# A change to a kernel

A Trainium2 kernel in Tile for eight cores. Each change is traced through the code before it is run; then its result is given, and at the end why.

## The inputs

From the reference program:

~~~python
D_MODEL = 1024
BATCH = 1
SEQ = 1024
DEPTH = 2
N_HEADS = 16
N_KV_HEADS = 4
HEAD_DIM = 64
GROUP = N_HEADS // N_KV_HEADS
ATTN_WIDTH = N_HEADS * HEAD_DIM
KV_WIDTH = N_KV_HEADS * HEAD_DIM
WINDOW = 128
BLOCK = 128
ATTN_IN = 2 * ATTN_WIDTH + 2 * KV_WIDTH
POOL_WIDTH = D_MODEL
POOL_WINDOWS = (2, 4, 8, 16)
N_POOL_GROUPS = len(POOL_WINDOWS)
POOL_GC = POOL_WIDTH // N_POOL_GROUPS
POOL_IN = 2 * POOL_WIDTH
N_MIXERS = 2
N_A = (DEPTH + 1) // 2
N_B = DEPTH // 2
EPS = 1e-6
DEPTH_2 = 1
GRID_W = 64
N_META = 16
NA_HEADS = 8
NA_HEAD_DIM = 64
NA_WIDTH = NA_HEADS * NA_HEAD_DIM
NA_WIN_H = 8
NA_WIN_W = 16
HG_HEADS = 4
HG_DK = 128
HG_DV = 128
HG_KDIM = HG_HEADS * HG_DK
HG_VDIM = HG_HEADS * HG_DV
HG_CHUNK = 16
D_FF = 4 * D_MODEL
IN_SPLIT = (NA_WIDTH, NA_WIDTH, NA_WIDTH,
            HG_KDIM, HG_KDIM, HG_KDIM, HG_VDIM, HG_VDIM,
            D_MODEL, D_MODEL)
IN_COLS = sum(IN_SPLIT)
_drawn_inputs = setup_float32
def setup_float32(seed=0):
    out = dict(first_inputs(seed))
    for name, value in second_inputs(seed + 1).items():
        if name != "x":
            out[name + "_2"] = value
    return out
def setup_float32(seed=0):
    import zlib
    import numpy as np
    out = dict(_drawn_inputs(seed))
    spreads = {}
    factors = {'attn_sinks': 8.0, 'hg_norm_2': 3.246, 'na_rpb_2': 8.0, 'hg_lb_logits_2': 3.477}
    for name, (base, spread) in spreads.items():
        noise = np.random.default_rng([zlib.crc32(name.encode()), seed]).standard_normal(out[name].shape)
        drawn = base * np.exp(spread * noise) if base else spread * noise
        out[name] = __import__('jax').numpy.asarray(drawn.astype(out[name].dtype))
    for name, factor in factors.items():
        out[name] = (out[name] * factor).astype(out[name].dtype)
    return out
def setup_inputs():
    return {k: jnp.asarray(v).astype(jnp.bfloat16) for k, v in setup_float32(0).items()}
~~~

## The kernel

This version passes the check below. Parts that the changes do not touch are left out, as marked.

~~~python
import ml_dtypes
import numpy as np
import concourse.bass as bass
import concourse.tile as tile
from concourse import mybir
from concourse.kernels.custom_comms.mesh import (
    tile_mesh_allgather_device,
    tile_mesh_alltoall_device,
)
BF = mybir.dt.bfloat16
F32 = mybir.dt.float32
U16 = mybir.dt.uint16
ACT = mybir.ActivationFunctionType
ALU = mybir.AluOpType
AX = mybir.AxisListType
G = [list(range(8))]
EPS = 1e-6
NEG = -1e30
NRING = 10
T2 = 17
T4 = 9
LEVELS = (1, 2, 4, 8, 16, 32, 64)
def input_shard_spec():
    return {}
# ... lines 25 to 40 left out
        for gi, w in enumerate((2, 4, 8, 16)):
# ... lines 42 to 69 left out
        same = (i // (2 * h)) == (j // (2 * h))
# ... lines 71 to 75 left out
def kernel(tc, ins, outs):
    nc = tc.nc
    v, s, pe, gp, sy = nc.vector, nc.scalar, nc.tensor, nc.gpsimd, nc.sync
    C = {k: nc.inline_tensor(a, name="cst_" + k) for k, a in _consts().items()}
    pid = nc.partition_id()
    lo, hi = slice(0, 64), slice(64, 128)
    import contextlib
    with contextlib.ExitStack() as ctx:
        P = lambda name, bufs: ctx.enter_context(tc.sbuf_pool(name=name, bufs=bufs))
# ... lines 85 to 90 left out
        dpool = ctx.enter_context(tc.tile_pool(name="dram", bufs=1, space=bass.MemoryType.DRAM))
        ctx.enter_context(nc.allow_non_contiguous_dma(reason="per-core columns and small tables"))
        ctx.enter_context(tc.manual_schedule())
        def mm_bank():
            return psum.tile([128, 512], F32, name="mm", tag="mm")
        def tr_bank():
            return psumt.tile([128, 1024], BF, name="tr", tag="tr")
        def t2(name, shape=(128, 8, 128), dt=BF):
            return ap.tile(list(shape), dt, name=name, tag="t2", bufs=T2)
        def t4(name, shape=(128, 1024), dt=F32):
            return ap.tile(list(shape), dt, name=name, tag="t4", bufs=T4)
        def wtile():
            return wp.tile([128, 8, 512], BF, name="w", tag="w")
        def kpn(src, p=128):
            return src.rearrange("(k p) n -> p k n", p=p)
        def wload(src, c0, n=512):
            t = wtile()
            sy.dma_start(out=t[:, :, :n], in_=kpn(src[:, c0 : c0 + n]))
            return t
        X = ins["x"][0]
# ... lines 111 to 113 left out
        ident = cp.tile([128, 128], BF, name="ident")
        s.dma_start(out=ident[:], in_=C["ident"][:])
        zt = ap.tile([23, 64], BF, name="zt")
        gp.memset(zt[:], 0.0)
        s.dma_start(out=zt[4:19, 17:48], in_=ins["na_rpb_2"][0, bass.ds(pid, 1)].rearrange("o a b -> (o a) b"))
        rows = cp.tile([44, 128], BF, name="rows")
        s.dma_start(out=rows[0:16], in_=ins["norm_g"][:].rearrange("i (k p) -> (i k) p", p=128))
        swa = cp.tile([128, 512], BF, name="swa")
# ... lines 122 to 125 left out
        mhalf = cp.tile([128, 4], F32, name="mhalf")
        gp.memset(mhalf[:], -0.5)
        CT = dpool.tile([3, 16, 23, 32], BF, name="CT")
        def row_load(i, vec):
            n = 4 if i == 5 else 8
            sy.dma_start(out=rows[8 * i : 8 * i + n], in_=vec.rearrange("(k p) -> k p", p=128))
        W1 = ins["attn_w_in"][0]
        W2 = ins["pool_w_in"][0]
        WI = ins["w_in_2"][0]
        w_kv = wload(W1, 1024)
        sink = cp.tile([128, 16], BF, name="sink")
# ... lines 137 to 144 left out
        bands = cp.tile([128, 4, 128], BF, name="bands")
        sy.dma_start(out=bands[:], in_=C["bands"][bass.ds(pid, 1)].rearrange("o p g n -> (o p) g n"))
        halo = cp.tile([128, 4, 16], BF, name="halo")
# ... lines 148 to 151 left out
        lbl = ap.tile([128, 2], BF, name="lbl")
# ... lines 153 to 160 left out
        fg = cp.tile([128, 1024], BF, name="fg")
        sy.dma_start(out=fg[:], in_=ins["final_g"][:].partition_broadcast(128))
        w_o2 = [wload(ins["pool_w_out"][0], 0), wload(ins["pool_w_out"][0], 512)]
        nab = cp.tile([128, 6, 384], BF, name="nab")
        def bias_rows(hh):
            for rl in range(8):
                d0 = 4 + rl - 4 * hh
                gp.dma_start(
                    out=nab[rl * 16 : rl * 16 + 16, hh * 3 : hh * 3 + 3, :].rearrange("p c (a b) -> p c a b", a=12),
                    in_=CT[:, :, d0 : d0 + 12, :].rearrange("c p a b -> p c a b"),
                )
        gT = cp.tile([128, 44], F32, name="gT")
        gcol = {}
        def put_gcol(r0, r1, names):
            tb = tr_bank()
            pe.transpose(tb[:, 0:r1], rows[0:r1], ident[0:r1, 0:r1])
            v.tensor_copy(gT[:, r0:r1], tb[:, r0:r1])
            for i, name in enumerate(names):
                gcol[name] = gT[:, r0 + 8 * i : r0 + 8 * i + (4 if name == "hg" else 8)]
        def sq(parts, n=128, eng="s"):
            ss = sp.tile([128, 2], F32, name="ss", tag="ss", bufs=4)
            for i, a in enumerate(parts):
                junk = sp.tile([128, 1024], BF, name="junk", tag="junk", bufs=1)
                w = a.shape[-1]
                if eng == "s":
                    s.activation(junk[:n, 0:w], a, ACT.Square, scale=1.0 / 32, accum_out=ss[:n, i : i + 1])
                else:
                    v.scalar_tensor_tensor(junk[:n, 0:w], a, 1.0 / 1024, a, ALU.mult, ALU.mult, accum_out=ss[:n, i : i + 1])
            return ss
        def rstd(ss, n=128, parts=2):
            if parts == 1:
                v.tensor_scalar(ss[:n, 0:1], ss[:n, 0:1], EPS, None, ALU.add)
            else:
                v.tensor_scalar(ss[:n, 0:1], ss[:n, 0:1], ss[:n, 1:2], EPS, ALU.add, ALU.add)
            if parts == 3:
                v.tensor_tensor(ss[:n, 0:1], ss[:n, 0:1], ss[:n, 2:3], ALU.add)
            r = sp.tile([128, 1], F32, name="r", tag="r", bufs=4)
            gp.tensor_tensor(r[:n], ss[:n, 0:1], mhalf[:n, 0:1], ALU.pow)
            return r
        halves = [slice(0, 512), slice(512, 1024)]
        def to_T(src, r, gname, out3, n=128, split=True):
            h = scaled(src, r, n, split)
            transposed(h, gname, out3, n)
        def scaled(src, r, n=128, split=True):
            h = sp.tile([128, 1024], BF, name="h", tag="h", bufs=2)
            v.tensor_scalar(h[:n, halves[0]], src[:, halves[0]], r[:n], None, ALU.mult)
            if split:
                s.activation(h[:n, halves[1]], src[:, halves[1]], ACT.Copy, scale=r[:n])
            else:
                v.tensor_scalar(h[:n, halves[1]], src[:, halves[1]], r[:n], None, ALU.mult)
            return h
        def transposed(h, gname, out3, n=128):
            tbs = [tr_bank(), tr_bank()]
            for k in range(8):
                pe.transpose(tbs[k // 4][:, (k % 4) * n : (k % 4) * n + n], h[:n, k * 128 : (k + 1) * 128], ident[:n, :n])
            for i in range(2 if n < 128 else 1):
                v.tensor_tensor(
                    out3[:, 4 * i : 4 * i + 4], tbs[i][:, 0 : 4 * n].rearrange("p (k n) -> p k n", k=4),
                    gcol[gname][:, 4 * i : 4 * i + 4, None].to_broadcast([128, 4, n]), ALU.mult,
                )
            if n == 128:
                for k in range(4):
                    s.activation(out3[:, 4 + k], tbs[1][:, k * n : k * n + n], ACT.Copy, scale=gcol[gname][:, 4 + k : 5 + k])
        def silu2(dst, src, n=512):
            th = sp.tile([128, 512], F32, name="th", tag="th", bufs=2)
            s.activation(th[:, :n], src, ACT.Tanh, scale=0.5)
            v.scalar_tensor_tensor(dst, th[:, :n], 1.0, src, ALU.add, ALU.mult)
# ... lines 228 to 242 left out
        kTs = [ap.tile([128, 2, 256], BF, name=f"kT{i}", tag="t2", bufs=T2) for i in range(2)]
# ... lines 244 to 258 left out
        flat = lambda t: t.rearrange("p j n -> p (j n)")
        def proj_T(w, hx):
            b = mm_bank()
            for j in range(4):
                for k in range(8):
                    pe.matmul(b[:, j * 128 : j * 128 + 128], w[:, k, j * 128 : j * 128 + 128], hx[:, k, :], start=k == 0, stop=k == 7)
            return b
        hO = hT[:, :, 128:256]
        def q_evac(c, b):
            s.activation(flat(qT[:, 4 * c : 4 * c + 4, :]), b[:], ACT.Copy, scale=0.125)
        nsink = cp.tile([128, 16], F32, name="nsink")
        v.tensor_scalar(nsink[:], sink[:], -1.0, None, ALU.mult)
        st = {}
        def att_m(u):
            c, two = divmod(u, 2)
            ll = slice(64 * two, 64 * two + 64)
            nm = sp.tile([128, 4], F32, name="nm", tag="nm")
# ... lines 276 to 289 left out
            es = sp.tile([128, 4], F32, name="es", tag="es")
            v.tensor_tensor(es[:], nm[:], hs, ALU.subtract)
            st[u] = banks, nm, es
        def att_e(u):
            banks, nm, es = st[u]
            pr = sp.tile([128, 4, 256], BF, name="pr", tag="pr", bufs=2)
            den = sp.tile([128, 4], F32, name="den", tag="den")
            for i in range(4):
                s.activation(pr[:, i], banks[i // 2][:, (i % 2) * 256 : (i % 2) * 256 + 256], ACT.Exp, bias=nm[:, i : i + 1], accum_out=den[:, i : i + 1])
            s.activation(es[:], es[:], ACT.Exp)
            st[u] = pr, den, es
        def att_n(u):
            pr, den, es = st[u]
            v.tensor_tensor(den[:], den[:], es[:], ALU.add)
            rd = sp.tile([128, 4], F32, name="rd", tag="rd")
            v.reciprocal(rd[:], den[:])
            for j in range(4):
                v.tensor_scalar(pr[:, j], pr[:, j], rd[:, j : j + 1], None, ALU.mult)
        def att_t(u):
            pr = st[u][0]
            tb = tr_bank()
            for j in range(4):
                for b in range(2):
                    pe.transpose(tb[:, (2 * j + b) * 128 : (2 * j + b) * 128 + 128], pr[:, j, b * 128 : b * 128 + 128], ident[:])
            pts = sp.tile([128, 1024], BF, name="pts", tag="pts", bufs=2)
            v.tensor_copy(pts[:], tb[:])
            st[u] = pts
# ... lines 317 to 330 left out
        def att_y(c):
            v.scalar_tensor_tensor(flat(yT[:, 4 * c : 4 * c + 4, :]), st["ob"][:], 0.5, flat(szT[:, 4 * c : 4 * c + 4, :]), ALU.mult, ALU.mult)
# ... lines 333 to 359 left out
        PC = [(0, slice(0, 512)), (1, slice(512, 768)), (1, slice(768, 1024))]
        def cols_mm(xT, w, ks, banks, i):
            n, cs = PC[i]
            o = slice(cs.start - 512 * n, cs.stop - 512 * n)
            for k in ks:
                pe.matmul(banks[i][:, o], xT[:, k, :], w[n][:, k, o], start=k == 0, stop=k == 7)
            return i, cs, banks[i][:, o]
        def first_half(xT, w):
            banks = [mm_bank() for _ in PC]
            for i in range(3):
                cols_mm(xT, w, range(4), banks, i)
            return banks
        def second_half(xT, w, banks):
            for i in range(3):
                yield cols_mm(xT, w, range(4, 8), banks, i)
        def square(src, dst):
            junk = sp.tile([128, 1024], BF, name="junk", tag="junk", bufs=1)
            s.activation(junk[:, 0 : src.shape[-1]], src, ACT.Square, scale=1.0 / 32, accum_out=dst)
# ... lines 378 to 385 left out
        ss_x1 = sp.tile([128, 4], F32, name="ss_x1", tag="ss1")
        for i, cs, b in second_half(yT, w_o1, x1_banks):
# ... lines 388 to 392 left out
        lb = ap.tile([128, 4], F32, name="lb")
# ... lines 394 to 407 left out
        amT = ap.tile([128, 8, 16], BF, name="amT")
# ... lines 409 to 413 left out
        def after(d, trigger):
            tc.add_manual_dep(
                d.ins, trigger.ins.name,
                mybir.DependencyInfo(mybir.DependencyClass.Sync, mybir.DependencyReason.DATA),
                reason="the gather goes first",
            )
        wtp = ap.tile([128, 8, 768], BF, name="wtp", tag="t12", bufs=1)
# ... lines 421 to 434 left out
        jrev = cp.tile([128, 128], BF, name="jrev")
        sy.dma_start(out=jrev[:], in_=C["jrev"][:])
        lvl = cp.tile([128, 11, 32], U16, name="lvl")
        sy.dma_start(out=lvl[:], in_=C["lvl"][:])
        nfg = cp.tile([128, 1024], BF, name="nfg")
# ... lines 440 to 443 left out
        for c in range(2):
            spz = t2("spz", (128, 4, 128))
            zb = proj_T(w_pz[c], h1T)
            if c == 0:
# ... lines 448 to 454 left out
                hh16 = sp.tile([128, 8, 16], F32, name="hh16", tag="hh16", bufs=1)
# ... lines 456 to 458 left out
            silu2(flat(spz[:]), zb[:])
            gp_ps = gcol["ps"][:, 4 * c : 4 * c + 4, None].to_broadcast([128, 4, 128])
            v.tensor_tensor(szs[:, 4 * c : 4 * c + 4], spz[:], gp_ps, ALU.mult)
        for ct in range(8):
            pe.matmul(hb8[:, ct], uh[:, ct * 128 : ct * 128 + 128], halo[:, ct // 2, :], start=True, stop=True)
        v.tensor_tensor(pT[:, :, 0:16], hb8, hh16[:], ALU.add)
        y2T = t2("y2T")
        for c in range(2):
            b = mm_bank()
            for j in range(4):
                g, m = (4 * c + j) // 2, (4 * c + j) % 2
                for k in range(2):
                    pe.matmul(b[:, j * 128 : j * 128 + 128], w_mix[:, 2 * g + k, m * 128 : m * 128 + 128], pT[:, 2 * g + k, :], start=k == 0, stop=k == 1)
            v.scalar_tensor_tensor(flat(y2T[:, 4 * c : 4 * c + 4, :]), b[:], 0.5, flat(szs[:, 4 * c : 4 * c + 4, :]), ALU.mult, ALU.mult)
        x2_banks = [mm_bank() for _ in PC]
        x2, y2 = t4("x2"), t4("y2")
        ss1 = sp.tile([128, 4], F32, name="ss1", tag="ss1")
        ss2 = sp.tile([128, 4], F32, name="ss2", tag="ss2")
        for i in range(3):
            _, cs, b = cols_mm(y2T, w_o2, range(8), x2_banks, i)
            v.tensor_tensor(x2[:, cs], b, x1[:, cs], ALU.add)
            v.tensor_tensor(y2[:, cs], x2[:, cs], fg[:, cs], ALU.mult)
            square(x2[:, cs], ss1[:, i : i + 1])
            square(y2[:, cs], ss2[:, i : i + 1])
        v.tensor_scalar(ss1[:, 0:1], ss1[:, 0:1], ss1[:, 1:2], EPS, ALU.add, ALU.add)
        v.tensor_tensor(ss2[:, 0:1], ss2[:, 0:1], ss2[:, 1:2], ALU.add)
        v.tensor_tensor(ss1[:, 0:1], ss1[:, 0:1], ss1[:, 2:3], ALU.add)
        v.tensor_scalar(ss2[:, 0:1], ss1[:, 0:1], EPS, ss2[:, 0:1], ALU.mult, ALU.add)
        v.tensor_tensor(ss2[:, 0:1], ss2[:, 0:1], ss2[:, 2:3], ALU.add)
        ra = sp.tile([128, 1], F32, name="ra", tag="ra")
        gp.tensor_tensor(ra[:], ss2[:, 0:1], mhalf[:, 0:1], ALU.pow)
        rx = sp.tile([128, 1], F32, name="rx", tag="rx")
        gp.tensor_tensor(rx[:], ss1[:, 0:1], mhalf[:, 0:1], ALU.pow)
        aT = t2("aT")
        to_T(y2[:], ra, "nx", aT[:])
        aTp = [t4(f"aT{i}", (128, 8, 2, 128), BF) for i in range(4)]
        with tc.collective(replica_groups=G, shared_outs=[a[:] for a in aTp], sems=4) as cc:
            for i in range(4):
                cc.remote_dma_broadcast_einops(aTp[i][:], aT[:, 2 * i : 2 * i + 2, :], remote_sem=cc.sems[i], repeat="R p k t -> S p R k t")
            trig = cc.last_trigger
            for i in range(4):
                cc.wait_inc(cc.sems[i], 16, acquire=[aTp[i][:]])
        x3 = t4("x3")
        v.tensor_scalar(x3[:], y2[:], rx[:], None, ALU.mult)
        sgT = t2("sgT", (128, 4, 128))
        silu2(flat(sgT[:]), proj_T(w_g, aT)[:])
        sgh = t2("sgh", (128, 4, 128))
        v.scalar_tensor_tensor(sgh[:], sgT[:], 0.5, gcol["hg"][:, :, None].to_broadcast([128, 4, 128]), ALU.mult, ALU.mult)
        NT = 1040
        u_ = t4("u_", (128, NT))
        nak = t2("nak", (64, NT))
        ivm = ap.tile([16, 128], BF, name="ivm")
        nvm = ap.tile([16, 64], BF, name="nvm")
        b = mm_bank()
        for t in range(2):
            for k in range(8):
                pe.matmul(b[:, t * 16 : t * 16 + 16], wtp[:, k, t * 128 : t * 128 + 128], amT[:, k, :], start=k == 0, stop=k == 7)
        v.tensor_copy(nak[:, 0:16], b[hi, 0:16])
        s.activation(u_[:, 0:16], b[:, 16:32], ACT.Tanh, scale=0.5)
        b = mm_bank()
        for k in range(8):
            pe.matmul(b[0:16, 0:192], amT[:, k, :], wtp[:, k, 320:512], start=k == 0, stop=k == 7)
        v.tensor_copy(nvm[:], b[0:16, 0:64])
        v.tensor_copy(ivm[:], b[0:16, 64:192])
        v.tensor_tensor(nab[:], nab[:], namv, ALU.add)
        first = []
        def wload2(out, src):
            h = out.shape[1] // 2
            d = sy.dma_start(out=out[:, 0:h], in_=src[:, 0:h])
            sy.dma_start(out=out[:, h:], in_=src[:, h:])
            if not first:
                after(d, trig)
                first.append(d)
        def full(src, c0):
            t = wtile()
            wload2(t[:], kpn(src[:, c0 : c0 + 512]))
            return t
        rows4 = lambda t: t[:].rearrange("p a b -> p (a b)").rearrange("p (k n) -> p k n", k=4)
# ... lines 537 to 539 left out
        for n in range(2):
            t = wtile()
            wload2(t[0:64], kpn(ins["w_na_out_2"][0][:, 512 * n : 512 * n + 512], 64))
            w_na.append(t)
        w_ow = [full(ins["w_o_2"][0], 512 * n) for n in range(2)]
        w_up = [full(ins["w_up_2"][0], 512 * n) for n in range(8)]
        w_dn = []
        for n in range(8):
            t = wtile()
            wload2(rows4(t), kpn(ins["w_down_2"][0][512 * n : 512 * n + 512, :]))
            w_dn.append(t)
        naq, qq, iv = t2("naq", (64, 1024)), t2("qq", (128, 1024)), t2("iv")
        def tp(m0, half):
            b = mm_bank()
            for k in range(8):
                pe.matmul(b[:], wtp[:, k, m0 : m0 + 128], aTp[k // 2][:, 4 * half : 4 * half + 4, k % 2, :], start=k == 0, stop=k == 7)
            return b
        F, Sx, Px = t4("F", (128, NT)), t4("Sx", (128, NT)), t4("Px", (128, NT))
        kk = t2("kk", (128, 1024))
        W0 = (0, 8, 24, 32)
        nvw = t4("nvw", (128, 4, 4, 4, 32), BF)
        lb_, c_, lbc, nc_ = (lb[:, i : i + 1] for i in range(4))
        gp.memset(Sx[hi, 0:16], 0.0)
        gp.memset(Px[lo, 0:16], 0.0)
        bz, bq = [mm_bank(), mm_bank()], [mm_bank()]
        for kp in range(4):
            for b, m0, half in ((bz[0], 128, 0), (bz[1], 128, 1), (bq[0], 256, 0)):
                for k in (2 * kp, 2 * kp + 1):
                    pe.matmul(b[:], wtp[:, k, m0 : m0 + 128], aTp[kp][:, 4 * half : 4 * half + 4, k % 2, :], start=k == 0, stop=k == 7)
        for half in range(2):
            s.activation(u_[:, 16 + 512 * half : 528 + 512 * half], bz[half][:], ACT.Tanh, scale=0.5)
        bq.append(tp(256, 1))
        ths = []
        for half in range(2):
            th = sp.tile([128, 512], F32, name="th", tag="th", bufs=2)
            s.activation(th[lo], bq[half][lo, :], ACT.Tanh, scale=0.5)
            ths.append(th)
            if half == 0:
                s.activation(Px[hi], u_[hi], ACT.Identity, scale=lb[hi, 3:4], bias=lb[hi, 1:2])
        tots = {1: F}
        def tot_of(h):
            n0 = 0 if h <= 8 else 16
            tot = tots[h]
            tv = tot[:, n0 // h :].rearrange("p (b two) -> p b two", two=2) if h > 1 else tot[:].rearrange("p (b two) -> p b two", two=2)
            return tv
        def next_tot(h):
            tv = tot_of(h)
            nb = tv.shape[1]
            nt = ap.tile([128, nb], F32, name=f"tot{h}")
            v.tensor_tensor(nt[:, :, None], tv[:, :, 0:1], tv[:, :, 1:2], ALU.mult)
            tots[2 * h] = nt
        v.tensor_scalar(F[:], u_[:], lb[:, 1:2], lb[:, 2:3], ALU.mult, ALU.add)
        v.tensor_scalar(Sx[lo], u_[lo], lb[lo, 3:4], lb[lo, 1:2], ALU.mult, ALU.add)
        for half in range(2):
            cs = halves[half]
            v.scalar_tensor_tensor(qq[lo, cs], ths[half][lo], 1.0, bq[half][lo, :], ALU.add, ALU.mult)
            if half:
                v.scalar_tensor_tensor(qq[hi, cs], ths[half][lo], 1.0, bq[half][lo, :], ALU.add, ALU.mult)
            else:
                gp.tensor_copy(qq[hi, cs], qq[lo, cs])
                next_tot(1)
            gp.tensor_tensor(Px[lo, 16 + 512 * half : 528 + 512 * half], qq[lo, cs], F[lo, 16 + 512 * half : 528 + 512 * half], ALU.mult)
        v.tensor_tensor(Sx[hi, 16:], qq[hi], F[hi, 16:], ALU.mult)
        s.copy(kk[lo], Sx[lo, 16:])
        s.copy(kk[hi], Px[hi, 16:])
        q3 = qq[:].rearrange("p (c t) -> p c t", c=8)
        k3 = kk[:].rearrange("p (c t) -> p c t", c=8)
        def nv_windows(half):
            b3 = bq[half][hi, :].rearrange("p (a r c) -> p a r c", r=4, c=64)
            for g in range(4):
                s.copy(nvw[hi, 2 * half : 2 * half + 2, g], b3[:, :, :, W0[g] : W0[g] + 32])
        def qk(half):
            cs = halves[half]
            b = tp(0, half)
            s.activation(
                naq[:, cs].rearrange("p (g r c) -> p r g c", g=4, r=8),
                b[lo, :].rearrange("p (r g c) -> p r g c", g=4, r=8), ACT.Copy, scale=0.125,
            )
            s.copy(nak[:, 16 + 512 * half : 528 + 512 * half], b[hi, :])
        def ivs(half):
            b = mm_bank()
            for j in range(4):
                for k in range(8):
                    pe.matmul(b[:, j * 128 : j * 128 + 128], aTp[k // 2][:, 4 * half + j, k % 2, :], wtp[:, k, 384:512], start=k == 0, stop=k == 7)
            s.copy(flat(iv[:, 4 * half : 4 * half + 4, :]), b[:])
        At, KsT, Qin = t2("At"), t2("KsT"), t2("Qin")
        Ac = ap.tile([128, 8, 32], BF, name="Ac", tag="t1", bufs=1)
        kmT = ap.tile([64, 16], BF, name="kmT")
        lev = {}
        def level(h):
            n0 = 0 if h <= 8 else 16
            nb = (NT - n0) // (2 * h)
            fl = lambda t: t[:, n0:].rearrange("p (b two h) -> p b two h", two=2, h=h)
            T = t2(f"T{h}", (128, NT))
            v.tensor_copy(fl(T)[:, :, 0], fl(Sx)[:, :, 0])
            s.copy(fl(T)[:, :, 1], fl(Px)[:, :, 1])
            tv = tot_of(h)
            e1, e0 = (tv[:, :, t : t + 1].to_broadcast([128, nb, h]) for t in (1, 0))
            if h < 64:
                gp.tensor_tensor(fl(Px)[:, :, 1], fl(Px)[:, :, 1], e0, ALU.mult)
                v.tensor_tensor(fl(Sx)[:, :, 0], fl(Sx)[:, :, 0], e1, ALU.mult)
            else:
                f3 = lambda t: t.rearrange("p c (two h) -> p c two h", two=2)
                Ko, Qo = f3(KsT[:]), f3(Qin[:])
                gp.tensor_tensor(Qo[lo, :, 1], fl(Px)[lo, :, 1], e0[lo], ALU.mult)
                s.copy(Ko[lo, :, 1], fl(Sx)[lo, :, 1])
                s.copy(Ko[hi, :, 0], fl(Px)[hi, :, 0])
                v.tensor_tensor(Ko[lo, :, 0], fl(Sx)[lo, :, 0], e1[lo], ALU.mult)
                v.tensor_tensor(Ko[hi, :, 1], fl(Px)[hi, :, 1], e0[hi], ALU.mult)
            if h > 1:
                next_tot(h)
            if h == 8:
                v.tensor_copy(kmT[:], Sx[lo, 0:16])
            lev[h] = T
        def q_in():
            fl = lambda t: t[:, 16:].rearrange("p (b two h) -> p b two h", two=2, h=64)
            e1 = tot_of(64)[:, :, 1:2].to_broadcast([128, 8, 64])
            Qo = Qin[:].rearrange("p c (two h) -> p c two h", two=2)
            v.tensor_tensor(Qo[hi, :, 0], fl(Sx)[hi, :, 0], e1[hi], ALU.mult)
            s.copy(Qo[hi, :, 1], fl(Sx)[hi, :, 1])
            s.copy(Qo[lo, :, 0], fl(Px)[lo, :, 0])
        def level_mm(h):
            T3 = lev[h][:, 16:].rearrange("p (c t) -> p c t", c=8)
            bf, bb = mm_bank(), mm_bank()
            w = max(h, 32)
            for c in range(8):
                o = slice(c * w, c * w + w)
                for blk in range(128 // (2 * h) if h >= 32 else 4):
                    if h >= 32:
                        r0, r1 = 2 * h * blk, 2 * h * blk + h
                        pe.matmul(bf[r0 : r0 + h, o], T3[lo, c, r0 : r0 + h], T3[lo, c, r1 : r1 + h], start=True, stop=True)
                        pe.matmul(bb[r1 : r1 + h, o], T3[hi, c, r1 : r1 + h], T3[hi, c, r0 : r0 + h], start=True, stop=True)
                    else:
                        r0 = 32 * blk
                        pe.matmul(bf[r0 : r0 + 32, o], T3[lo, c, r0 : r0 + 32], T3[lo, c, r0 : r0 + 32], start=True, stop=True)
                        pe.matmul(bb[r0 : r0 + 32, o], T3[hi, c, r0 : r0 + 32], T3[hi, c, r0 : r0 + 32], start=True, stop=True)
            lev[h] = (bf, bb, w)
        def level_out(h):
            bf, bb, w = lev[h]
            for t, bk in enumerate((bf, bb)):
                b3 = bk[:, 0 : 8 * w].rearrange("p (c n) -> p c n", c=8)
                if h >= 32:
                    for blk in range(64 // h):
                        r = (2 * h * blk, 2 * h * blk + h)
                        (s.copy if t == 0 else v.tensor_copy)(At[r[t] : r[t] + h, :, r[1 - t] : r[1 - t] + h], b3[r[t] : r[t] + h])
                elif h == 1 and t == 0:
                    v.tensor_copy(Ac[:], b3)
                else:
                    n = 2 * (16, 8, 4, 2, 1).index(h) + t
                    v.copy_predicated(Ac[:], lvl[:, n : n + 1, :].to_broadcast([128, 8, 32]), b3)
        def diag_mm():
            b = mm_bank()
            for c in range(8):
                for blk in range(4):
                    r0 = 32 * blk
                    pe.matmul(b[r0 : r0 + 32, c * 32 : c * 32 + 32], k3[:, c, r0 : r0 + 32], q3[:, c, r0 : r0 + 32], start=True, stop=True)
            lev["d"] = b
        def diag_out():
            v.copy_predicated(Ac[:], lvl[:, 10:11, :].to_broadcast([128, 8, 32]), lev["d"][:, 0:256].rearrange("p (c n) -> p c n", c=8))
        def merge():
            for blk in range(4):
                r = slice(32 * blk, 32 * blk + 32)
                (v.tensor_copy, s.copy)[blk % 2](At[r, :, 32 * blk : 32 * blk + 32], Ac[r])
        vw = t2("vw", (128, 4, 4, 64))
        ona = t2("ona", (64, 8, 128))
        k3n = nak[:, 16:].rearrange("p (r c) -> p r c", c=64)
        ona4 = ona[:].rearrange("p s (r c) -> p (s r) c", c=64)
        na = {}
        def na_v():
            tb = tr_bank()
            for rb in range(4):
                for g in range(4):
                    o = (rb * 4 + g) * 64
                    pe.transpose(tb[:, o : o + 64], nvw[hi, rb, g].rearrange("p r c -> p (r c)"), ident[hi, 64:128])
            s.copy(vw[:].rearrange("p a b c -> p (a b c)"), tb[:])
        def na_s(i):
            hh, g = divmod(i, 4)
            cv = (0, 1, 1, 2)[g]
            b = mm_bank()
            lq = naq[:, i * 128 : i * 128 + 128]
            pe.matmul(b[:, 0:384], jrev[:], nab[:, hh * 3 + 2 - cv, :], start=True, stop=False, skip_group_check=True)
            pe.matmul(b[:, 0:384], lq, k3n[:, 4 * hh : 4 * hh + 12, W0[g] : W0[g] + 32], start=False, stop=True, skip_group_check=True)
            pe.matmul(b[:, 384:400], lq, nak[:, 0:16], start=True, stop=True, skip_group_check=True)
            na[i] = b
        def na_e(i):
            b = na[i]
            nm = sp.tile([128, 1], F32, name="nm1", tag="nm1")
            v.tensor_reduce(nm[:], b[:, 0:400], AX.X, ALU.max, negate=True)
            pr = sp.tile([128, 400], BF, name="prn", tag="prn", bufs=3)
            den = sp.tile([128, 1], F32, name="den1", tag="den1")
            s.activation(pr[:], b[:, 0:400], ACT.Exp, bias=nm[:], accum_out=den[:])
            na[i] = pr, den
        def na_n(i):
            pr, den = na[i]
            rd = sp.tile([128, 1], F32, name="rd1", tag="rd1")
            v.reciprocal(rd[:], den[:])
            v.tensor_scalar(pr[:], pr[:], rd[:], None, ALU.mult)
        def na_t(i):
            pr = na[i][0]
            tb = tr_bank()
            for j in range(3):
                pe.transpose(tb[:, j * 128 : j * 128 + 128], pr[:, j * 128 : j * 128 + 128], ident[:])
            pe.transpose(tb[0:16, 384:512], pr[:, 384:400], ident[:])
            na[i] = tb
        def na_c(i):
            tb = na[i]
            pt = sp.tile([128, 512], BF, name="ptn", tag="ptn", bufs=3)
            s.copy(pt[:, 0:384], tb[:, 0:384])
            s.copy(pt[0:16, 384:512], tb[0:16, 384:512])
            na[i] = pt
        def na_o(i):
            hh, g = divmod(i, 4)
            pt = na[i]
            if g == 0:
                na["ob"] = mm_bank()
            ob = na["ob"]
            o = slice(g * 128, g * 128 + 128)
            for j in range(3):
                pe.matmul(ob[lo, o], vw[:, hh + j, g, :], pt[:, j * 128 : j * 128 + 128], start=j == 0, stop=False, skip_group_check=True)
            pe.matmul(ob[lo, o], nvm[:], pt[0:16, 384:512], start=False, stop=True, skip_group_check=True)
            if g == 3:
                o4 = ob[lo].rearrange("p (g r c) -> p r g c", g=4, r=8)
                dst = ona4[:, 8 * hh : 8 * hh + 8, :].rearrange("p r (g c) -> p r g c", g=4)
                (s.copy, v.tensor_copy)[hh](dst, o4)
        tgl = t4("tgl", (128, 8, 2, 128), BF)
        def gate(gi, half):
            b = tp(512 + 128 * gi, half)
            s.activation(tgl[:, 4 * half : 4 * half + 4, gi, :], b[:].rearrange("p (r t) -> p r t", r=4), ACT.Tanh, scale=0.5)
        Kst, Sb, oh = t2("Kst"), t2("Sb"), t2("oh")
        Dc = ap.tile([128, 8], F32, name="Dc")
        km = ap.tile([16, 64], BF, name="km")
        St = t4("St", (128, 8, 128))
        def state_init():
            tot = tots[128]
            gp.tensor_copy(Dc[lo], tot[lo])
            for j in range(8):
                gp.tensor_copy(Dc[hi, j : j + 1], tot[hi, 7 - j : 8 - j])
            gp.memset(St[hi, 0, :], 0.0)
            gp.memset(Sb[hi, 7, :], 0.0)
            tb = tr_bank()
            pe.transpose(tb[0:16, 0:64], kmT[:], ident[lo, 0:64])
            s.copy(km[:], tb[0:16, 0:64])
            b = mm_bank()
            pe.matmul(b[lo, 0:128], km[:], ivm[:], start=True, stop=True)
            s.copy(St[lo, 0, :], b[lo, 0:128])
        def state_t():
            tbs = [tr_bank(), tr_bank()]
            for i, c in enumerate((0, 7, 1, 6, 2, 5, 3, 4)):
                pe.transpose(tbs[i // 4][:, (i % 4) * 128 : (i % 4) * 128 + 128], KsT[:, c, :], ident[:])
            v.tensor_copy(flat(Kst[:, 0:4]), tbs[0][:, 0:512])
            s.copy(flat(Kst[:, 4:8]), tbs[1][:, 0:512])
        def state_u():
            U = [mm_bank(), mm_bank()]
            slot = {0: 0, 7: 1, 1: 2, 6: 3, 2: 4, 5: 5, 3: 6, 4: 7}
            for j in range(7):
                for half, c in ((lo, j), (hi, 7 - j)):
                    pe.matmul(U[j // 4][half, (j % 4) * 128 : (j % 4) * 128 + 128], Kst[:, slot[c], half], iv[:, c, :], start=True, stop=True)
            lev["U"] = U
        def scan(j):
            v.scalar_tensor_tensor(St[:, j + 1, :], St[:, j, :], Dc[:, j : j + 1], lev["U"][j // 4][:, (j % 4) * 128 : (j % 4) * 128 + 128], ALU.mult, ALU.add)
            s.copy(Sb[hi, 6 - j], St[hi, j + 1])
        def state_out():
            bA, bB = mm_bank(), mm_bank()
            for i, c in enumerate((3, 4, 2, 5, 1, 6, 0, 7)):
                b = (bA, bB)[i // 4]
                o = slice((c - 2) * 128, (c - 1) * 128) if i < 4 else slice((c % 4) * 128 if c < 2 else (c - 4) * 128, ((c % 4) + 1) * 128 if c < 2 else (c - 3) * 128)
                pe.matmul(b[:, o], At[:, c, :], iv[:, c, :], start=True, stop=False)
                pe.matmul(b[:, o], Qin[:, c, :], Sb[:, c, :], start=False, stop=True)
            s.activation(flat(oh[:, 2:6, :]), bA[:], ACT.Copy, scale=0.5)
            v.tensor_scalar(flat(oh[:, 0:2, :]), bB[:, 0:256], 0.5, None, ALU.mult)
            v.tensor_scalar(flat(oh[:, 6:8, :]), bB[:, 256:512], 0.5, None, ALU.mult)
        tg = t4("tg", (128, 8, 2, 128), BF)
        onr = t2("onr", (64, 8, 128))
        ohr = t2("ohr")
        a2a = lambda o, i_: tile_mesh_alltoall_device(tc, o, i_, "R P S F -> S P R F", replica_groups=G)
        nv_windows(0)
        level(1)
        qk(0)
        nv_windows(1)
        level_mm(1)
        level(2)
        level_out(1)
        qk(1)
        level_mm(2)
        level(4)
        level_out(2)
        na_s(0)
        level_mm(4)
        ivs(0)
        na_v()
        level(8)
        level_out(4)
        na_e(0)
        level_mm(8)
        na_s(1)
        ivs(1)
        level(16)
        level_out(8)
        na_n(0)
        diag_mm()
        level_mm(16)
        na_t(0)
        gate(0, 0)
        level(32)
        level_out(16)
        na_e(1)
        na_c(0)
        diag_out()
        level_mm(32)
        level(64)
        state_init()
        na_o(0)
        na_s(2)
        state_t()
        level_mm(64)
        q_in()
        na_n(1)
        state_u()
        level_out(32)
        na_t(1)
        gate(0, 1)
        for j in range(3):
            scan(j)
        merge()
        level_out(64)
        s.copy(Sb[lo, 0:4], St[lo, 0:4])
        for j in range(3, 7):
            scan(j)
        v.tensor_copy(Sb[lo, 4:8], St[lo, 4:8])
        state_out()
        a2a(ohr[:], oh[:])
        na_e(2)
        na_c(1)
        na_s(3)
        na_o(1)
        for i in range(2, 8):
            na_n(i)
            na_t(i)
            if i < 7:
                na_e(i + 1)
            if i < 6:
                na_s(i + 2)
            na_c(i)
            if i < 4:
                gate(1, i - 2)
            na_o(i)
            if i == 3:
                a2a(tg[:].rearrange("p s g t -> p s (g t)"), tgl[:].rearrange("p s g t -> p s (g t)"))
        a2a(onr[:], ona[:])
        bnas = [mm_bank(), mm_bank()]
        for n in range(2):
            for j in range(4):
                o = slice(j * 128, j * 128 + 128)
                for k in range(8):
                    pe.matmul(bnas[n][:, o], w_na[n][0:64, k, o], onr[:, k, :], start=k == 0, stop=k == 7)
        tas = t4("tas", (128, 8, 128))
        for n in range(2):
            v.scalar_tensor_tensor(tas[:, 4 * n : 4 * n + 4], tg[:, 4 * n : 4 * n + 4, 0, :], 1.0, bnas[n][:].rearrange("p (j t) -> p j t", j=4), ALU.add, ALU.mult)
        o4 = t2("o4", (128, 4, 128), F32)
        ohr4 = ohr[:].rearrange("p (h two) n -> p h two n", two=2)
        v.tensor_tensor(o4[:], ohr4[:, :, 0], ohr4[:, :, 1], ALU.add)
        ssq = sp.tile([128, 4], F32, name="ssq", tag="ssq")
        for i in range(4):
            junk = sp.tile([128, 1024], BF, name="junk", tag="junk", bufs=1)
            s.activation(junk[:, 0:128], o4[:, i], ACT.Square, scale=128**-0.5, accum_out=ssq[:, i : i + 1])
        rq = sp.tile([128, 4], F32, name="rq", tag="rq")
        v.tensor_scalar(ssq[:], ssq[:], EPS, None, ALU.add)
        gp.tensor_tensor(rq[:], ssq[:], mhalf[:], ALU.pow)
        og = t2("og", (128, 512))
        for i in range(4):
            v.tensor_scalar(og[:, i * 128 : i * 128 + 128], o4[:, i], rq[:, i : i + 1], None, ALU.mult)
        tb = tr_bank()
        for i in range(4):
            pe.transpose(tb[:, i * 128 : i * 128 + 128], og[:, i * 128 : i * 128 + 128], ident[:])
        ogT = t2("ogT", (128, 4, 128))
        v.tensor_tensor(flat(ogT[:]), tb[:, 0:512], flat(sgh[:]), ALU.mult)
        mixT = t2("mixT")
        w_hgv = rows4(w_hg)
        for n in range(2):
            bh = mm_bank()
            for j in range(4):
                o = slice(j * 128, j * 128 + 128)
                for k in range(4):
                    pe.matmul(bh[:, o], w_hgv[:, k, 512 * n + j * 128 : 512 * n + j * 128 + 128], ogT[:, k, :], start=k == 0, stop=k == 3)
            tb_ = sp.tile([128, 4, 128], F32, name="tb_", tag="th", bufs=2)
            v.scalar_tensor_tensor(tb_[:], tg[:, 4 * n : 4 * n + 4, 1, :], 1.0, bh[:].rearrange("p (j t) -> p j t", j=4), ALU.add, ALU.mult)
            v.tensor_tensor(mixT[:, 4 * n : 4 * n + 4], tas[:, 4 * n : 4 * n + 4], tb_[:], ALU.add)
        x4 = t4("x4")
        ss4 = sp.tile([128, 2], F32, name="ss4", tag="ss4")
        for n in range(2):
            ns = halves[n]
            b = mm_bank()
            for k in range(8):
                pe.matmul(b[:], mixT[:, k, :], w_ow[n][:, k, :], start=k == 0, stop=k == 7)
            v.scalar_tensor_tensor(x4[:, ns], b[:], 0.5, x3[:, ns], ALU.mult, ALU.add)
        mT = t2("mT")
        to_T(x4[:], rstd(sq([x4[:, a] for a in halves])), "nm", mT[:])
        hid = ap.tile([128, 32, 128], BF, name="hid", tag="t12", bufs=1)
        for n in range(8):
            b = proj_T(w_up[n], mT)
            rl = sp.tile([128, 512], F32, name="rl", tag="th", bufs=2)
            s.activation(rl[:], b[:], ACT.Relu)
            v.tensor_tensor(flat(hid[:, 4 * n : 4 * n + 4, :]), rl[:], b[:], ALU.mult)
        x5 = t4("x5")
        bs = [mm_bank(), mm_bank()]
        for kk_ in range(32):
            wd = rows4(w_dn[kk_ // 4])
            for n in range(2):
                pe.matmul(bs[n][:], hid[:, kk_, :], wd[:, kk_ % 4, 512 * n : 512 * n + 512], start=kk_ == 0, stop=kk_ == 31)
        for n in range(2):
            v.tensor_tensor(x5[:, halves[n]], bs[n][:], x4[:, halves[n]], ALU.add)
        r = rstd(sq([x5[:, a] for a in halves]))
        fin = t2("fin", (128, 1024))
        fall = [t4(f"fall{i}", (128, 8, 256), BF) for i in range(4)]
        for i in range(4):
            c = slice(256 * i, 256 * i + 256)
            v.scalar_tensor_tensor(fin[:, c], x5[:, c], r[:], nfg[:, c], ALU.mult, ALU.mult)
        with tc.collective(replica_groups=G, shared_outs=[a[:] for a in fall], sems=4) as cc:
# ... lines 958 to 964 left out
~~~

## The check

Each version is built for the chip and then run in the instruction-level simulator with its race detector on. The run must end, and the outputs must be finite and agree with the reference within bounds. A version can fail by a data race, a semaphore race, a deadlock, NaN or inf, wrong values, a read of memory that it has not written, or a refusal by the build. The simulator fills memory that was never written with NaN and refuses most reads of bytes that still belong to an earlier tile. Tile gives a tile its slot at its first write; tiles of one tag take their slots in the order in which the code first writes them, while other ready work may be reordered; a deadlock over slots is found when the kernel is built.

## Change 1, to the kernel above

~~~diff
--- before.py
+++ after.py
@@ -557,25 +557,20 @@
         F, Sx, Px = t4("F", (128, NT)), t4("Sx", (128, NT)), t4("Px", (128, NT))
         kk = t2("kk", (128, 1024))
         W0 = (0, 8, 24, 32)
-        nvw = t4("nvw", (128, 4, 4, 4, 32), BF)
+        nvw = [t2(f"nvw{i}", (128, 2, 4, 4, 32)) for i in range(2)]
         lb_, c_, lbc, nc_ = (lb[:, i : i + 1] for i in range(4))
         gp.memset(Sx[hi, 0:16], 0.0)
         gp.memset(Px[lo, 0:16], 0.0)
-        bz, bq = [mm_bank(), mm_bank()], [mm_bank()]
+        bq = [mm_bank(), mm_bank()]
         for kp in range(4):
-            for b, m0, half in ((bz[0], 128, 0), (bz[1], 128, 1), (bq[0], 256, 0)):
+            for half in range(2):
                 for k in (2 * kp, 2 * kp + 1):
-                    pe.matmul(b[:], wtp[:, k, m0 : m0 + 128], aTp[kp][:, 4 * half : 4 * half + 4, k % 2, :], start=k == 0, stop=k == 7)
-        for half in range(2):
-            s.activation(u_[:, 16 + 512 * half : 528 + 512 * half], bz[half][:], ACT.Tanh, scale=0.5)
-        bq.append(tp(256, 1))
+                    pe.matmul(bq[half][:], wtp[:, k, 256:384], aTp[kp][:, 4 * half : 4 * half + 4, k % 2, :], start=k == 0, stop=k == 7)
         ths = []
         for half in range(2):
             th = sp.tile([128, 512], F32, name="th", tag="th", bufs=2)
             s.activation(th[lo], bq[half][lo, :], ACT.Tanh, scale=0.5)
             ths.append(th)
-            if half == 0:
-                s.activation(Px[hi], u_[hi], ACT.Identity, scale=lb[hi, 3:4], bias=lb[hi, 1:2])
         tots = {1: F}
         def tot_of(h):
             n0 = 0 if h <= 8 else 16
@@ -588,40 +583,51 @@
             nt = ap.tile([128, nb], F32, name=f"tot{h}")
             v.tensor_tensor(nt[:, :, None], tv[:, :, 0:1], tv[:, :, 1:2], ALU.mult)
             tots[2 * h] = nt
-        v.tensor_scalar(F[:], u_[:], lb[:, 1:2], lb[:, 2:3], ALU.mult, ALU.add)
-        v.tensor_scalar(Sx[lo], u_[lo], lb[lo, 3:4], lb[lo, 1:2], ALU.mult, ALU.add)
+        def nv_windows(half):
+            b3 = bq[half][hi, :].rearrange("p (a r c) -> p a r c", r=4, c=64)
+            for g in range(4):
+                s.copy(nvw[half][hi, :, g], b3[:, :, :, W0[g] : W0[g] + 32])
         for half in range(2):
             cs = halves[half]
             v.scalar_tensor_tensor(qq[lo, cs], ths[half][lo], 1.0, bq[half][lo, :], ALU.add, ALU.mult)
-            if half:
-                v.scalar_tensor_tensor(qq[hi, cs], ths[half][lo], 1.0, bq[half][lo, :], ALU.add, ALU.mult)
-            else:
-                gp.tensor_copy(qq[hi, cs], qq[lo, cs])
-                next_tot(1)
-            gp.tensor_tensor(Px[lo, 16 + 512 * half : 528 + 512 * half], qq[lo, cs], F[lo, 16 + 512 * half : 528 + 512 * half], ALU.mult)
-        v.tensor_tensor(Sx[hi, 16:], qq[hi], F[hi, 16:], ALU.mult)
-        s.copy(kk[lo], Sx[lo, 16:])
-        s.copy(kk[hi], Px[hi, 16:])
+            gp.tensor_copy(qq[hi, cs], qq[lo, cs])
+        for half in range(2):
+            cs = halves[half]
+            c0 = 16 + 512 * half
+            zs = slice(0 if half == 0 else c0, c0 + 512)
+            ps = slice(c0, c0 + 512)
+            bz = tp(128, half)
+            s.activation(u_[:, ps], bz[:], ACT.Tanh, scale=0.5)
+            v.tensor_scalar(F[:, zs], u_[:, zs], lb[:, 1:2], lb[:, 2:3], ALU.mult, ALU.add)
+            gp.tensor_tensor(Px[lo, ps], qq[lo, cs], F[lo, ps], ALU.mult)
+            s.activation(Px[hi, zs], u_[hi, zs], ACT.Identity, scale=lb[hi, 3:4], bias=lb[hi, 1:2])
+            v.tensor_tensor(Sx[hi, ps], qq[hi, cs], F[hi, ps], ALU.mult)
+            v.tensor_scalar(Sx[lo, zs], u_[lo, zs], lb[lo, 3:4], lb[lo, 1:2], ALU.mult, ALU.add)
+            if half == 0:
+                nv_windows(0)
+                nv_windows(1)
+        next_tot(1)
         q3 = qq[:].rearrange("p (c t) -> p c t", c=8)
         k3 = kk[:].rearrange("p (c t) -> p c t", c=8)
-        def nv_windows(half):
-            b3 = bq[half][hi, :].rearrange("p (a r c) -> p a r c", r=4, c=64)
-            for g in range(4):
-                s.copy(nvw[hi, 2 * half : 2 * half + 2, g], b3[:, :, :, W0[g] : W0[g] + 32])
+        def kk_copy():
+            s.activation(kk[:], u_[:, 16:], ACT.Identity, scale=lb[:, 3:4], bias=lb[:, 1:2])
         def qk(half):
+            lev["qk"] = tp(0, half)
+        def qk_out(half):
             cs = halves[half]
-            b = tp(0, half)
+            b = lev["qk"]
             s.activation(
                 naq[:, cs].rearrange("p (g r c) -> p r g c", g=4, r=8),
                 b[lo, :].rearrange("p (r g c) -> p r g c", g=4, r=8), ACT.Copy, scale=0.125,
             )
             s.copy(nak[:, 16 + 512 * half : 528 + 512 * half], b[hi, :])
         def ivs(half):
-            b = mm_bank()
+            b = lev["iv"] = mm_bank()
             for j in range(4):
                 for k in range(8):
                     pe.matmul(b[:, j * 128 : j * 128 + 128], aTp[k // 2][:, 4 * half + j, k % 2, :], wtp[:, k, 384:512], start=k == 0, stop=k == 7)
-            s.copy(flat(iv[:, 4 * half : 4 * half + 4, :]), b[:])
+        def iv_out(half):
+            s.copy(flat(iv[:, 4 * half : 4 * half + 4, :]), lev["iv"][:])
         At, KsT, Qin = t2("At"), t2("KsT"), t2("Qin")
         Ac = ap.tile([128, 8, 32], BF, name="Ac", tag="t1", bufs=1)
         kmT = ap.tile([64, 16], BF, name="kmT")
@@ -631,8 +637,9 @@
             nb = (NT - n0) // (2 * h)
             fl = lambda t: t[:, n0:].rearrange("p (b two h) -> p b two h", two=2, h=h)
             T = t2(f"T{h}", (128, NT))
-            v.tensor_copy(fl(T)[:, :, 0], fl(Sx)[:, :, 0])
-            s.copy(fl(T)[:, :, 1], fl(Px)[:, :, 1])
+            if h < 64:
+                v.tensor_copy(fl(T)[:, :, 0], fl(Sx)[:, :, 0])
+                s.copy(fl(T)[:, :, 1], fl(Px)[:, :, 1])
             tv = tot_of(h)
             e1, e0 = (tv[:, :, t : t + 1].to_broadcast([128, nb, h]) for t in (1, 0))
             if h < 64:
@@ -646,7 +653,9 @@
                 s.copy(Ko[hi, :, 0], fl(Px)[hi, :, 0])
                 v.tensor_tensor(Ko[lo, :, 0], fl(Sx)[lo, :, 0], e1[lo], ALU.mult)
                 v.tensor_tensor(Ko[hi, :, 1], fl(Px)[hi, :, 1], e0[hi], ALU.mult)
-            if h > 1:
+                v.tensor_copy(fl(T)[:, :, 0], fl(Sx)[:, :, 0])
+                s.copy(fl(T)[:, :, 1], fl(Px)[:, :, 1])
+            if 1 < h < 64:
                 next_tot(h)
             if h == 8:
                 v.tensor_copy(kmT[:], Sx[lo, 0:16])
@@ -710,8 +719,10 @@
             for rb in range(4):
                 for g in range(4):
                     o = (rb * 4 + g) * 64
-                    pe.transpose(tb[:, o : o + 64], nvw[hi, rb, g].rearrange("p r c -> p (r c)"), ident[hi, 64:128])
-            s.copy(vw[:].rearrange("p a b c -> p (a b c)"), tb[:])
+                    pe.transpose(tb[:, o : o + 64], nvw[rb // 2][hi, rb % 2, g].rearrange("p r c -> p (r c)"), ident[hi, 64:128])
+            lev["vw"] = tb
+        def vw_out():
+            s.copy(vw[:].rearrange("p a b c -> p (a b c)"), lev["vw"][:])
         def na_s(i):
             hh, g = divmod(i, 4)
             cv = (0, 1, 1, 2)[g]
@@ -763,14 +774,18 @@
                 (s.copy, v.tensor_copy)[hh](dst, o4)
         tgl = t4("tgl", (128, 8, 2, 128), BF)
         def gate(gi, half):
-            b = tp(512 + 128 * gi, half)
+            lev["g", gi, half] = tp(512 + 128 * gi, half)
+        def gate_out(gi, half):
+            b = lev["g", gi, half]
             s.activation(tgl[:, 4 * half : 4 * half + 4, gi, :], b[:].rearrange("p (r t) -> p r t", r=4), ACT.Tanh, scale=0.5)
         Kst, Sb, oh = t2("Kst"), t2("Sb"), t2("oh")
         Dc = ap.tile([128, 8], F32, name="Dc")
         km = ap.tile([16, 64], BF, name="km")
         St = t4("St", (128, 8, 128))
         def state_init():
-            tot = tots[128]
+            tot = tots[128] = ap.tile([128, 8], F32, name="tot128")
+            t64 = tot_of(64)
+            gp.tensor_tensor(tot[:, :, None], t64[:, :, 0:1], t64[:, :, 1:2], ALU.mult)
             gp.tensor_copy(Dc[lo], tot[lo])
             for j in range(8):
                 gp.tensor_copy(Dc[hi, j : j + 1], tot[hi, 7 - j : 8 - j])
@@ -812,79 +827,87 @@
         onr = t2("onr", (64, 8, 128))
         ohr = t2("ohr")
         a2a = lambda o, i_: tile_mesh_alltoall_device(tc, o, i_, "R P S F -> S P R F", replica_groups=G)
-        nv_windows(0)
         level(1)
+        level_mm(1)
         qk(0)
-        nv_windows(1)
-        level_mm(1)
+        kk_copy()
         level(2)
+        qk_out(0)
         level_out(1)
+        level_mm(2)
         qk(1)
-        level_mm(2)
         level(4)
+        qk_out(1)
         level_out(2)
+        level_mm(4)
         na_s(0)
-        level_mm(4)
-        ivs(0)
         na_v()
         level(8)
+        vw_out()
         level_out(4)
-        na_e(0)
         level_mm(8)
-        na_s(1)
+        ivs(0)
+        diag_mm()
+        level(16)
+        iv_out(0)
+        level_out(8)
+        level_mm(16)
         ivs(1)
-        level(16)
-        level_out(8)
-        na_n(0)
-        diag_mm()
-        level_mm(16)
-        na_t(0)
-        gate(0, 0)
         level(32)
+        iv_out(1)
+        state_init()
         level_out(16)
-        na_e(1)
-        na_c(0)
         diag_out()
         level_mm(32)
+        na_s(1)
         level(64)
-        state_init()
-        na_o(0)
-        na_s(2)
+        na_e(0)
         state_t()
         level_mm(64)
+        gate(0, 0)
+        na_e(1)
         q_in()
-        na_n(1)
         state_u()
+        merge()
+        scan(0)
+        na_n(0)
+        scan(1)
+        na_t(0)
+        scan(2)
+        s.copy(Sb[lo, 0:4], St[lo, 0:4])
+        gate(0, 1)
+        scan(3)
         level_out(32)
-        na_t(1)
-        gate(0, 1)
-        for j in range(3):
-            scan(j)
-        merge()
+        scan(4)
         level_out(64)
-        s.copy(Sb[lo, 0:4], St[lo, 0:4])
-        for j in range(3, 7):
-            scan(j)
+        scan(5)
+        scan(6)
         v.tensor_copy(Sb[lo, 4:8], St[lo, 4:8])
+        gate_out(0, 0)
         state_out()
         a2a(ohr[:], oh[:])
-        na_e(2)
-        na_c(1)
-        na_s(3)
-        na_o(1)
-        for i in range(2, 8):
-            na_n(i)
-            na_t(i)
+        na_c(0)
+        gate_out(0, 1)
+        na_s(2)
+        na_n(1)
+        na_t(1)
+        for i in range(1, 8):
+            na_o(i - 1)
             if i < 7:
                 na_e(i + 1)
             if i < 6:
                 na_s(i + 2)
             na_c(i)
-            if i < 4:
-                gate(1, i - 2)
-            na_o(i)
-            if i == 3:
+            if i in (1, 2):
+                gate(1, i - 1)
+            if i < 7:
+                na_n(i + 1)
+                na_t(i + 1)
+            if i in (1, 2):
+                gate_out(1, i - 1)
+            if i == 2:
                 a2a(tg[:].rearrange("p s g t -> p s (g t)"), tgl[:].rearrange("p s g t -> p s (g t)"))
+        na_o(7)
         a2a(onr[:], ona[:])
         bnas = [mm_bank(), mm_bank()]
         for n in range(2):
~~~

### Trace

**1. The hunks, in order.**
- `nvw`: one t4 tile becomes two t2 tiles, `nvw0` and `nvw1`.
- q/z projections: `bq` takes two mm banks at once, and z moves to `tp(128, half)`, one bank per half.
- Gates: F, Px and Sx are written per half by `zs`/`ps`. `qq[hi]` is a gpsimd copy for both halves. `nv_windows` moves up, and `next_tot(1)` follows the loop.
- `kk_copy` rebuilds kk from `u_`.
- `qk`, `ivs`, `na_v` and `gate` are split into a PE part and an evacuation, through `lev`.
- `level`: for h = 64 the T copies come last, and `next_tot` is dropped.
- `state_init` makes `tot128` on gpsimd.
- The schedule is reordered, and `na_o` lags one trip in the loop.

**2. nvw.** Each tile holds 2·4·4·32 = 1024 bf16 elements, 2048 bytes, below the tag's largest (NT = 1040, 2080 bytes). `nv_windows(half)` writes `nvw[half][hi, :, g]` as [64, 2, 4, 32]. Its source `b3` has 512/(4·64) = 2 for a, so shapes match. `na_v` reads `nvw[rb // 2][hi, rb % 2, g]`: rb 0 gives tile 0 row 0, rb 2 gives tile 1 row 0, rb 3 gives tile 1 row 1. Only partitions 64–127 are written and only they are read.

**3. Do the t2 and t4 rings hold?** t4 has nine slots. During the z loop the live tiles are x3, aT0–3, u_, F, Sx and Px: exactly nine. y2 has its last read in x3. The next first writes are St (`state_init`) and tgl (`gate_out(0, 0)`). F ends with level(1) and u_ with `kk_copy`, both earlier, so both find slots. For t2 in the same stretch: aT, sgh, nak, qq, kk, nvw0, nvw1, naq and T1, about nine of 17. By level(64), qq, kk and nvw are finished; sgh, nak, naq, iv, vw, KsT, Qin and two T tiles remain. At, Kst, Sb, oh, ohr, ona and onr bring that to at most 16. Space is enough.

**4. Does every column of F, Sx and Px have a writer?** Half 0 has `zs` = 0:528 and `ps` = 16:528; half 1 has 528:1040 for both. `u_[:, 0:16]` comes from the earlier meta tanh. F, Px[hi] and Sx[lo] cover 0:1040. Sx[hi] and Px[lo] cover 16:1040, and their first 16 columns are the two gpsimd memsets. `next_tot(1)` sits after both halves, so it reads a whole F.

**5. qq and kk values.** The removed vector write of `qq[hi]` for half 1 had the same operands as the lo write, so the copy gives the same value. Its operands are all in SBUF, legal for GPSIMD, and Tile carries the dependency to the `Sx[hi]` product. Old kk was Sx[lo] and Px[hi], each `u·lb3 + lb1`; `kk_copy` computes that on all partitions from u_, which nothing overwrites. It precedes `diag_mm`.

**6. Totals.** `1 < h < 64` still makes tots 4 to 64; tots[2] comes from `next_tot(1)`. Sizes: tots[16] has 65 entries, `tot_of(16)` drops one, leaving 32 pairs; tots[32] has 32, tots[64] has 16, so `tot_of(64)` has 8 pairs. `tot128` is [128, 8] and matches. `state_init` follows level(32), where tots[64] is made, and level(8), where kmT is written. All operands of the gpsimd multiply are in SBUF.

**7. level(64).** Here Sx and Px are only read, since products go to Ko and Qo. Copying T afterwards changes no value. For smaller h the T copies still precede the in-place products.

**8. Split evacuations.** `lev["qk"]` is read by `qk_out(0)` before `qk(1)` replaces it; `lev["iv"]` likewise. `na_s(0)` reads nak up to column 784, in half 1; `qk_out(1)` precedes it. `state_u` follows `iv_out(1)`. `vw_out` precedes any `na_o`. All four `gate_out` calls precede the tg exchange at i = 2.

**9. mm banks up to level_mm(64): does any wait close a circle?** The pool's size is in left-out lines. PSUM has eight banks and `to_T` holds two tr banks, which suggests six for mm. Live counts: bq 2 plus bz 2; level_mm(16): na_s(0), diag, the pair and ivs(1), 5; state_init's bank follows `iv_out(1)`, 5; level_mm(32) plus na_s(0) and na_s(1), 4. `na_e(0)` frees one, level_mm(64) makes 5, gate(0,0) makes 6, and `na_e(1)` brings it to 5.

**10. state_u.** Live are level 32 (2), level 64 (2) and gate(0,0): U[0] is the sixth, U[1] would be the seventh. U[1]'s first matmul, j = 4, waits until `level_out(32)` frees a bank. Can that run while PE stands there? Vector before it has merge, scans 0–3 and `na_n(0)`. Scans 0–3 read `lev["U"][j // 4]` = U[0], whose four matmul pairs are already issued. Scalar before it has merge copies, Sb copies and the St copy after scan(2). None needs a PE result behind U[1]. `na_t(0)` and `gate(0, 1)` sit behind U[1], and their consumers come after `state_out`. So `level_out(32)` runs, U[1] gets its bank, and only then `scan(4)` reads it. gate(0,1) then fits: level 64 (2), gate(0,0), U (2) and itself are six at most. The earlier version likewise let U wait on a later `level_out(32)`: level 32, ob, na_s(2), level 64 and U make eight.

**11. Small rings.** den of item 0 now lives across `na_e(1)` until `na_n(0)`, so tag den1 needs two slots. The sp default is left out; were it one, exp(1) would hold na_s(1)'s bank and U[0] would wait on it. That is an open point that no printed line decides as a fault. prn and ptn have three slots and at most two are live. For tr, `na_v`'s bank ends at `vw_out`, state_t's two end in its own copies, and `na_c(0)` precedes `na_t(1)`.

**12. The attention loop.** Trip i = 1: na_o(0) reads pt from `na_c(0)`, na_e(2) reads na_s(2), then na_s(3), na_c(1), na_n(2), na_t(2). Middle, i = 5: na_o(4) has g = 0 and opens a new ob after na_o(3) closed the first; na_s(7) is the last score. Trip i = 7: na_o(6) and na_c(7), with `na_o(7)` afterwards, before `a2a(onr[:], ona[:])`.

**13. At and the states.** merge writes the diagonal 32-blocks after `diag_out`; `level_out(32)` and `level_out(64)` write disjoint blocks, all before `state_out`. `Sb[lo, 0:4]` follows scan(2), which wrote St 3; `Sb[lo, 4:8]` follows scan(6).

**14. Weighing.** No unwritten read and no changed value was found. The riskiest new access is U[1]'s first matmul waiting on a bank; it closes because `scan(3)` and `level_out(32)` precede `scan(4)` and need only U[0]. The remaining doubt is the unprinted pool sizes, which would show as a deadlock. The forecast is that the check passes.

Verdict before the run: it passes the check (chance of passing: 85 in 100).

### Result

The version passed the check.

## Why change 1 passed

A near version deadlocked:

~~~text
concourse.bass_interp.DeadlockException: Deadlock detected!
Tile nvw_1144 (needed by I-1188, InstTensorCopy from kernel.py::589) is waiting for a slot of tag 't4' of pool 'act' (bufs=9); all of that tag's slots are held by F_1140, Px_1142, Sx_1141, aT0_984, aT1_985, aT2_986, aT3_987, u__1039, x3_998.
Tile w_1104 (needed by I-1105, InstDMACopy from kernel.py::527) is waiting for a slot of tag 'w' (without tag= or offset=, a tile's tag is its name) of pool 'weights' (bufs=10); all of that tag's slots are held by w_1074, w_1077, w_1080, w_1083, w_1086, w_1089, w_1092, w_1095, w_1098, w_1101.
[cut]
~~~

From that version to this one:

~~~diff
--- before.py
+++ after.py
@@ -558,5 +558,5 @@
         kk = t2("kk", (128, 1024))
         W0 = (0, 8, 24, 32)
-        nvw = t4("nvw", (128, 4, 4, 4, 32), BF)
+        nvw = [t2(f"nvw{i}", (128, 2, 4, 4, 32)) for i in range(2)]
         lb_, c_, lbc, nc_ = (lb[:, i : i + 1] for i in range(4))
         gp.memset(Sx[hi, 0:16], 0.0)
@@ -587,5 +587,5 @@
             b3 = bq[half][hi, :].rearrange("p (a r c) -> p a r c", r=4, c=64)
             for g in range(4):
-                s.copy(nvw[hi, 2 * half : 2 * half + 2, g], b3[:, :, :, W0[g] : W0[g] + 32])
+                s.copy(nvw[half][hi, :, g], b3[:, :, :, W0[g] : W0[g] + 32])
         for half in range(2):
             cs = halves[half]
@@ -611,6 +611,5 @@
         k3 = kk[:].rearrange("p (c t) -> p c t", c=8)
         def kk_copy():
-            s.copy(kk[lo], Sx[lo, 16:])
-            s.copy(kk[hi], Px[hi, 16:])
+            s.activation(kk[:], u_[:, 16:], ACT.Identity, scale=lb[:, 3:4], bias=lb[:, 1:2])
         def qk(half):
             lev["qk"] = tp(0, half)
@@ -721,5 +720,5 @@
                 for g in range(4):
                     o = (rb * 4 + g) * 64
-                    pe.transpose(tb[:, o : o + 64], nvw[hi, rb, g].rearrange("p r c -> p (r c)"), ident[hi, 64:128])
+                    pe.transpose(tb[:, o : o + 64], nvw[rb // 2][hi, rb % 2, g].rearrange("p r c -> p (r c)"), ident[hi, 64:128])
             lev["vw"] = tb
         def vw_out():
~~~

The place where this could break most easily is the first write of the windows inside the z loop. After `if half == 0:` the scalar engine runs both `nv_windows` calls before the half 1 tanh into `u_`. At that point tag t4 has all nine slots in use: x3, aT0 to aT3, u_, F, Sx and Px.

The near version allocated nvw with `t4`, so its first `s.copy` needed a tenth slot. Its message says exactly this: I-1188, a tensor copy, waits for t4 (bufs=9), held by those nine tiles. All nine still have later accesses. The half 1 writes of u_ and Px stand behind that copy on the same in-order engine, so no slot could come free. The waiting weight tile w_1104 is likely a consequence.

This version takes `t2(f"nvw{i}", (128, 2, 4, 4, 32))`, a tag of 17 slots; of the tiles in the printed lines only sgh, nak, qq and at most aT hold one there. The copy and the transpose index the two tiles consistently. The hunk in `kk_copy` has no part in this deadlock. It mends a second fault that the refused build never reached: called after `level(1)`, the near version's copies would have read Sx and Px after their in-place products.

In the kernel before the change, nvw stood in t4 too. There `nv_windows(0)` ran after the last reads of `u_`, whose slot could serve. The deciding rule, that a first write must get a slot of its tag, comes from the check's description and the message. Since the near version was refused at build, it gives no program.

On a chip. No chip run of this version is shown, and a pass in the simulator leaves that open.

The trace in hindsight. The forecast was right. Step 3 decided it: t4 holds "exactly nine" during the z loop, the same nine tiles as in the message, and step 2 puts both nvw tiles in t2. It did not say that a nvw in t4 would be the tenth.

Step 8 is false in a number: "reads nak up to column 784". The rows reach to 784, but the window `W0[0]` is 32 wide, so the last column read is 16 + 11·64 + 31 = 751. That is still in half 1, so `qk_out(1)` is still needed.

Step 3 also miscounts t2 in the z loop: kk, naq and T1 get their slots at first writes in `kk_copy`, `qk_out(0)` and `level(1)`, all after the loop. The true count is lower, so its conclusion stands.

Steps 9 and 10 rest on a guess of six mm banks, and step 11 on the unprinted default of pool sp. The pass settles that neither produces a deadlock, not the sizes themselves.

To carry over. When a tile's first write is moved earlier in an engine's order, list which tiles of its tag still have accesses to come at the new place, and check that one slot is free without work queued behind that write.
